# A change to a kernel

A Trainium2 kernel in Tile. Each change is traced through the code before it is run; then its result is given, and at the end why.

## The inputs

From the reference program:

~~~python
D_MODEL = 1024
BATCH = 1
SEQ = 512
DEPTH = 2
D_FF = 4 * D_MODEL
EPS = 1e-6
NEG_BIG = -1e30
M_HEADS = 4
M_DIM = D_MODEL // 16
M_WIDTH = M_HEADS * M_DIM
M_CONV = 4
M_CHUNK = 128
A_HEADS = 4
A_DIM = D_MODEL // 16
A_WIDTH = A_HEADS * 2 * A_DIM
ROT_DIM = A_DIM // 4
ROPE_THETA = 500000.0
Q_BLOCK = 128
H_HEADS = 4
H_DK = D_MODEL // 16
H_DV = D_MODEL // 16
H_WIDTH = H_HEADS * H_DV
H_CHUNK = 64
D_MIX = M_WIDTH + A_WIDTH + H_WIDTH
M_COLS = 4 * M_WIDTH + 2 * M_HEADS
A_COLS = 3 * A_WIDTH
H_COLS = 4 * H_WIDTH
D_IN = M_COLS + A_COLS + H_COLS
N_A_LAYERS = DEPTH // 2
N_B_LAYERS = DEPTH - N_A_LAYERS
D_FF_2 = ((8 * D_MODEL // 3 + 255) // 256) * 256
N_FFN_PER_LAYER = 2
POOL_WINDOWS = (2, 4, 8, 16)
POOL_GROUPS = len(POOL_WINDOWS)
POOL_GROUP_DIM = D_MODEL // POOL_GROUPS
ATTN_GROUPS = ((128, 1), (512, 4), (2048, 16))
N_ATTN_GROUPS = len(ATTN_GROUPS)
HEAD_DIM = 64
HEADS_PER_GROUP = D_MODEL // (2 * HEAD_DIM)
O_WIDTH = HEADS_PER_GROUP * HEAD_DIM
def setup_inputs(seed=0):
    out = dict(first_inputs(seed))
    for name, value in second_inputs(seed + 1).items():
        if name != "x":
            out[name + "_2"] = value
    return out
def setup_inputs(seed=0):
    import zlib
    import numpy as np
    out = dict(_drawn_inputs(seed))
    spreads = {}
    factors = {'mlstm_norm_g': 22.603,
     'diff_q_norm_g': 4.649,
     'diff_k_norm_g': 4.394,
     'diff_subln_g': 4.06,
     'hgrn_lb_param': 2.904,
     'hgrn_norm_g': 24.03,
     'kv_norm_gain_2': 61.357,
     'norm2_g': 2.84,
     'pool_scale_2': 23.56,
     'norm_gain_2': 4.376}
    for name, (base, spread) in spreads.items():
        noise = np.random.default_rng([zlib.crc32(name.encode()), seed]).standard_normal(out[name].shape)
        drawn = base * np.exp(spread * noise) if base else spread * noise
        out[name] = __import__('jax').numpy.asarray(drawn.astype(out[name].dtype))
    for name, factor in factors.items():
        out[name] = (out[name] * factor).astype(out[name].dtype)
    return out
~~~

## The kernel

This version passes the check below. Parts that the changes do not touch are left out, as marked.

~~~python
import math
from contextlib import ExitStack, contextmanager
import concourse.bass as bass
import concourse.tile as tile
from concourse import mybir
F32 = mybir.dt.float32
F32R = mybir.dt.float32r
I32 = mybir.dt.int32
U8 = mybir.dt.uint8
AF = mybir.ActivationFunctionType
OP = mybir.AluOpType
AX = mybir.AxisListType
PSUM = bass.MemoryType.PSUM
T = 512
D = 1024
KD = D // 128
KP = 4
EPS = 1e-6
NEG = -1e30
MAGIC = 1.5 * 2.0 ** 23
NATURAL = [slice(c * 128, (c + 1) * 128) for c in range(4)]
BYCLASS = [slice(r, T, 4) for r in range(4)]
FULL = slice(0, T)
HALVES = [slice(0, T // 2), slice(T // 2, T)]
LEVELS = [64, 32, 16, 8, 4, 2, 1]
# ... lines 26 to 32 stand in the diff
        self.h, self.l, self.t0 = h, l, t0
    def at(self, k, tok):
        s = slice(tok.start - self.t0, tok.stop - self.t0, tok.step)
        return self.h[:, k, s], self.l[:, k, s]
class Norm:
    def __init__(self, r, R):
        self.r, self.R, self.acc, self.last = r, R, {}, {}
def go(stream):
# ... lines 41 to 45 left out
class Side:
    def __init__(self, stream):
        self.stream, self.done, self.value = stream, False, None
    def run(self):
        self.value = yield from self.stream
        self.done = True
    def join(self):
        while not self.done:
            yield 0.5
        return self.value
def weave(stream):
    live = [[0.0, stream]]
    while live:
# ... lines 59 to 64 left out
        if isinstance(y, Side):
            live.append([e[0], y.run()])
        else:
            e[0] += y
class Kern:
    def __init__(self, ctx, tc, d):
        self.tc, self.nc, self.d = tc, tc.nc, d
        p = lambda name, **kw: ctx.enter_context(tc.tile_pool(name=name, **kw))
        self.const = p("const", bufs=1)
        self.big = p("big", bufs=SLABS)
        self.wpool = p("wpool", bufs=1)
        self.tmp = p("tmp", bufs=1)
        self.mm = p("mm", bufs=3, space=PSUM)
        self.ax = p("ax", bufs=2, space=PSUM)
        self.hx = p("hx", bufs=2, space=PSUM)
        self.hold = p("hold", bufs=1, space=PSUM)
        self.dram = p("dram", bufs=1, space=bass.MemoryType.DRAM)
    @contextmanager
    def phase(self, name):
        with self.tc.tile_pool(name=name, bufs=1) as p:
            outer, self.ph = getattr(self, "ph", None), p
            yield p
            self.ph = outer
    def tt(self, tag, n=T, dt=F32):
        return self.tmp.tile([128, T], dt, name=tag, tag=tag, bufs=TMP[tag])[:, :n]
    def small(self, tag, shape, bufs=2):
        return self.tmp.tile(list(shape), F32, name=tag, tag=tag, bufs=bufs)
    def slab(self, name, dt=F32):
        return self.big.tile([128, 8 * T], dt, name=name, tag="slab", bufs=SLABS)
    def acts(self, name):
        return self.slab(name).rearrange("p (k t) -> p k t", k=8)
    def pair(self, name):
        return Pair(*(self.slab(name + x, F32R).rearrange("p (k t) -> p k t", k=8) for x in "hl"))
    def half_pair(self, name, tok):
        v = self.slab(name, F32R).rearrange("p (x k t) -> p x k t", x=2, k=8)
        return Pair(v[:, 0], v[:, 1], tok.start)
    def ps(self):
        return self.mm.tile([128, 512], F32, name="ps_mm", tag="mm")
# ... lines 103 to 106 left out
    def aux(self):
        return self.ax.tile([128, 512], F32, name="ps_ax", tag="ax")
    def setup(self):
# ... lines 110 to 112 left out
        ji = self.tt("t_up", 128, I32)
# ... lines 114 to 141 left out
    def g2(self, l, n):
        o = (l * 6 + n) * KD
        return self.colA[:, o:o + KD]
    def colb(self, which, l=0):
        o = {"norm1": 0, "norm2": 16, "kv": 32, "pool": 40, "conv": 48, "lb": 80}[which]
        n = {"norm1": 8, "norm2": 8, "kv": 8, "pool": 8, "conv": 16, "lb": 2}[which]
        return self.colB[:, o + l * n:o + (l + 1) * n]
    def piece(self, w, rows, c0, n=256):
# ... lines 150 to 170 left out
    def gemm_f(self, w, c0, X, ks=range(8), r0=0, n=256, tok=FULL):
        nc = self.nc
        nt = tok.stop - tok.start
        nm = n // 128
        banks = [self.ps() for _ in range(nm * nt // T or 1)]
        outs = [banks[m * nt // T][:, m * nt % T:m * nt % T + nt] for m in range(nm)]
        share = nt < T
        i = 0
        for seg in self.segments(ks):
            W = self.piece(w, [r0 + k for k in seg], c0, n)
            for m, ps in enumerate(outs):
                for a, k in enumerate(seg):
                    wh, wl = (x[:, a, m * 128:m * 128 + 128] for x in (W.h, W.l))
                    xh, xl = X.at(k, tok)
                    first = i + a == 0 and not (share and m)
                    last = i + a == len(ks) - 1 and not (share and m < nm - 1)
                    nc.tensor.matmul(ps, wh, xh, start=first, stop=False)
                    nc.tensor.matmul(ps, wh, xl, start=False, stop=False)
                    nc.tensor.matmul(ps, wl, xh, start=False, stop=last)
                yield len(seg) * 3 * nt / 2400
            i += len(seg)
        return list(enumerate(outs))
    def gemm_t(self, w, c0, X, toks, n=256):
        nc = self.nc
        banks = [self.ps() for _ in range(len(toks) // 2)]
        outs = [banks[c // 2][:, (c % 2) * n:(c % 2) * n + n] for c in range(len(toks))]
        for seg in self.segments(range(KD)):
            W = self.piece(w, seg, c0, n)
            for c, (ps, tok) in enumerate(zip(outs, toks)):
                for a, k in enumerate(seg):
                    xh, xl = X.at(k, tok)
                    wh, wl = W.h[:, a, :n], W.l[:, a, :n]
                    nc.tensor.matmul(ps, xh, wh, start=c % 2 == 0 and k == 0, stop=False)
                    nc.tensor.matmul(ps, xl, wh, start=False, stop=False)
                    nc.tensor.matmul(ps, xh, wl, start=False, stop=c % 2 == 1 and k == KD - 1)
                yield len(seg) * 3 * n / 2400
        return list(enumerate(outs))
    def split(self, X, k, src, tok=FULL, g=None):
        nc = self.nc
        h, l = X.at(k, tok)
        if g is None:
            nc.scalar.activation(h, src, AF.Copy)
            nc.vector.tensor_tensor(l, src, h.bitcast(F32), op=OP.subtract)
        else:
            nc.scalar.activation(h, src, AF.Copy, scale=g)
            nc.vector.scalar_tensor_tensor(l, src, g, h.bitcast(F32), op0=OP.mult, op1=OP.subtract)
    def norm(self, name):
        return Norm(self.small("r4_" + name, (128, 4)), self.tt("R"))
    def square(self, st, k, src, tok):
        nc = self.nc
        n, t0 = tok.stop - tok.start, tok.start
        sq = self.tt("sq_acc" if k == 0 else "sq", n)
        nc.scalar.activation(sq, src, AF.Square)
        if k == 0:
            st.acc[t0] = sq
        elif k == KD - 1:
            st.last[t0] = sq
        else:
            nc.gpsimd.tensor_tensor(st.acc[t0], st.acc[t0], sq, op=OP.add)
    def rstd(self, st, tok, out, by=None, times=None):
        nc = self.nc
        ps = self.aux()
# ... lines 233 to 240 left out
        r, ps = out[:, sl], ps[:, sl]
        if by is None:
            nc.vector.tensor_scalar(v, ps, 1.0 / D, EPS, op0=OP.mult, op1=OP.add)
        else:
            nc.vector.tensor_tensor(v, ps, by[:, sl], op=OP.mult)
            nc.vector.tensor_tensor(v, v, by[:, sl], op=OP.mult)
            nc.vector.tensor_scalar(v, v, 1.0 / D, EPS, op0=OP.mult, op1=OP.add)
# ... lines 248 to 252 left out
    def spread(self, r, R, tok):
        nc = self.nc
        ps = self.aux()
        for c in range(tok.start // 128, tok.stop // 128):
            nc.tensor.matmul(ps[:, NATURAL[c]], r[:, c:c + 1].to_broadcast([128, 128]), self.ident,
                             start=True, stop=True)
        nc.scalar.activation(R[:, tok], ps[:, tok], AF.Copy)
    def feed(self, X, nm, k, gains, tok):
        src = self.h[:, k, tok]
        self.split(X, k, src, tok, gains[:, k:k + 1])
        self.square(nm, k, src, tok)
    def finish(self, nm, tok):
        self.rstd(nm, tok, nm.r)
        self.spread(nm.r, nm.R, tok)
    def load_x(self, x, nxt):
        nc = self.nc
        self.h = self.acts("h")
        raws = []
        for c in range(4):
            raw = self.wpool.tile([128, KP, 256], F32, name="w_raw", bufs=WB[0]).rearrange("p a b -> p (a b)")
            for a in range(2):
                (nc.sync, nc.scalar)[a].dma_start(raw[:, a * 512:a * 512 + 512], x[c * 128:(c + 1) * 128, a * 512:a * 512 + 512])
            raws.append(raw)
        self.setup()
        X, nm = self.pair("X"), self.norm("pre")
        for x, tok in enumerate(HALVES):
            for kk in range(0, KD, 2):
                ps = self.aux()
# ... lines 281 to 287 left out
            self.finish(nm, tok)
        return X, nm
    def store_x(self, out, tok):
        nc = self.nc
        for c in range(tok.start // 128, tok.stop // 128):
            ov = self.slab("out")
            for half in range(2):
                ps = self.aux()
                for j in range(4):
                    nc.tensor.transpose(ps[:, NATURAL[j]], self.h[:, half * 4 + j, NATURAL[c]], self.ident)
                (nc.vector.tensor_copy(ov[:, :512], ps) if half == 0 else nc.scalar.activation(ov[:, 512:1024], ps, AF.Copy))
                nc.sync.dma_start(out[c * 128:(c + 1) * 128, half * 512:half * 512 + 512], ov[:, half * 512:half * 512 + 512])
    def down(self, w, j0, n, hid, consume, first=False, last=False, tok=FULL):
        for mp in range(KD // 2):
            for m, ps in (yield from self.gemm_f(w, mp * 256, hid, range(n), j0, tok=tok)):
                consume(first, last, mp * 2 + m, ps, tok)
    def relu2_ffn(self, start, proj, w_up, w_down, gains):
        nc = self.nc
        nxt = {}
        def up(j0, hid, s, tok):
            for m, ps in (yield from self.gemm_f(w_up, j0 * 128, X, tok=tok)):
                n = tok.stop - tok.start
                t, a = self.tt("t_up", n), self.tt("t_act", n)
                nc.vector.scalar_tensor_tensor(t, ps, 0.0, R[:, tok], op0=OP.max, op1=OP.mult)
                nc.scalar.activation(a, t, AF.Square)
                self.split(hid, s + m, a, tok)
        def consume(first, last, m, ps, tok):
            hm = self.h[:, m, tok]
            nc.vector.tensor_tensor(hm, hm, ps, op=OP.add)
            if last:
                self.feed(*nxt["X"], m, gains, tok)
        def part(tok):
# ... lines 320 to 322 left out
            yield from self.down(w_down, 0, 8, hid, consume, tok=tok)
        chunks = [(j, 8) for j in range(0, 32, 8)]
        yield from start()
        X, nm = yield from proj(HALVES[0])
        R = nm.R
# ... lines 328 to 331 left out
        for j, n in chunks[1:]:
            hid = self.pair("hid")
            for s in range(0, n, 2):
                yield from up(j + s, hid, s, FULL)
            if prev:
                yield from self.down(w_down, *prev, consume)
            prev = (j, n, hid)
        nxt["X"] = (self.pair("X"), self.norm("pre"))
# ... lines 340 to 346 stand in the diff
        def up(j0, hid, s, tok):
            n = tok.stop - tok.start
            ts = []
            for m, pg in (yield from self.gemm_f(w_gate, j0 * 128, X, tok=tok)):
                t = self.tt("t_up", n)
                nc.vector.tensor_tensor(t, pg, R[:, tok], op=OP.mult)
                nc.scalar.activation(t, t, AF.Silu)
                ts.append(t)
            for m, pu in (yield from self.gemm_f(w_up, j0 * 128, X, tok=tok)):
                a = self.tt("t_act", n)
                nc.vector.tensor_tensor(a, ts[m], pu, op=OP.mult)
                self.split(hid, s + m, a, tok)
        def consume(first, last, m, ps, tok):
            fm = f[0][:, m, tok]
            if first:
                nc.scalar.activation(fm, ps, AF.Copy)
            else:
                nc.vector.tensor_tensor(fm, fm, ps, op=OP.add)
            if last:
                self.square(pn, m, fm, tok)
        chunks = [(0, 8), (8, 8), (16, 6)]
        prev = None
        for j, n in chunks:
            hid = self.pair("hid")
            steps = [(s, FULL) for s in range(0, n, 2)]
            if j == 0:
# ... lines 373 to 378 stand in the diff
                yield from self.down(w_down, *prev, consume, first=prev[0] == 0)
            prev = (j, n, hid)
        pn = self.norm("post")
        for tok in HALVES:
            yield from self.down(w_down, *prev, consume, last=True, tok=tok)
            self.postnorm(f[0], pn, gain, tok, by=nm.r, times=0.5)
            after(tok)
    def postnorm(self, f, pn, gain, tok, by=None, times=None):
        nc = self.nc
# ... lines 388 to 396 stand in the diff
        def after(tok):
            if not got:
                got["X"], got["n"] = self.pair("X"), self.norm("pre")
            for k in range(KD):
                self.feed(got["X"], got["n"], k, gains, tok)
            if finish:
                self.finish(got["n"], tok)
        return (lambda: got["X"]), (lambda: got["n"]), after
    def out_proj(self, Y, w, gain, after, ks):
        nc = self.nc
        f, pn = self.acts("f"), self.norm("post")
        for tok in HALVES:
            for mp in range(KD // 2):
                for m, ps in (yield from self.gemm_f(w, mp * 256, Y, ks, tok=tok)):
                    fm = f[:, mp * 2 + m, tok]
                    nc.scalar.activation(fm, ps, AF.Copy)
                    self.square(pn, mp * 2 + m, fm, tok)
            self.postnorm(f, pn, gain, tok)
            after(tok)
    def first_consts(self):
        nc, c = self.nc, self.ph
        z = self.tt("t_up")
# ... lines 419 to 435 left out
        for hs in LEVELS:
# ... lines 437 to 447 left out
            nc.vector.tensor_tensor(blk[:, 0:1], blk[:, 0:1], blk[:, 1:2], op=OP.add)
            tf = self.tt("t_act")
# ... lines 450 to 456 left out
    def layer_consts(self, l):
        nc, c, d = self.nc, self.ph, self.d
        def row(name, ap, n):
            t = c.tile([128, n], F32, name="row_" + name) if name else self.tt("t_act", n)
            nc.gpsimd.dma_start(t, ap.to_broadcast([128, n]))
# ... lines 462 to 476 left out
        pr = self.tt("t_up", 128).rearrange("p (a d) -> p a d", a=2)
# ... lines 478 to 480 left out
        nc.vector.tensor_reduce(sm, pr, axis=AX.X, op=OP.add)
        nc.scalar.activation(sm, sm, AF.Exp)
        nc.vector.tensor_tensor(self.lam, sm[:, 0:1], sm[:, 1:2], op=OP.subtract)
        nc.vector.tensor_scalar(self.lam, self.lam, init, None, op0=OP.add)
        if l:
            p0, p1 = self.colb("lb", 0), self.colb("lb", 1)
# ... lines 487 to 500 left out
    def first_mixers(self, l, X, nm, gains):
        nc, d = self.nc, self.d
        self.layer_consts(l)
        W, Wo = d["w_in"][l], d["w_out"][l]
# ... lines 505 to 512 left out
        qk = self.slab("s_qk").rearrange("p (x k t) -> p x k t", x=2, k=4)
        order = [6, 7, 0, 1, 2, 3, 4, 5]
        got = []
        def heads(hds, tok):
            for hd in hds:
                yield from self.diff_head(hd, tok, qk[:, 0], qk[:, 1], v, mix[:, :, 256:768])
        yield from self.hgrn(l, W, X, nm, s1)
        H = Side(self.hgrn_heads(s1, s4, mix[:, :, 768:1024]))
        yield H
        am, em = yield from self.mlstm(l, W, X, nm, s2, mq)
        M = Side(self.mlstm_heads(am, em, s2, mq, mix[:, :, 0:256]))
        yield M
        sides = [H, M]
        for mp in range(2):
# ... lines 527 to 538 left out
        def proj(tok):
# ... lines 540 to 543 left out
            Y = self.half_pair("Y", tok)
# ... lines 545 to 589 left out
        for t, c0 in zip(og, (3336, 768)):
# ... lines 591 to 599 left out
    def mlstm(self, l, W, X, nm, s2, qk):
        nc, ph = self.nc, self.ph
        r, R = nm.r, nm.R
        cw = self.colb("conv", l)
        v1 = s2[:, 1024:2064].rearrange("p (c h d) -> p c h d", c=4, d=65)
        M = s2[:4, 3088:3600]
        gt = self.tt("sq")
        for _, ps in (yield from self.gemm_f(W, [(1024, 32, 0), (1028, 32, 32), (1060, 64, 64)], X, n=128)):
# ... lines 608 to 614 left out
        nc.scalar.activation(e, e, AF.Exp, scale=-1.0)
# ... lines 616 to 620 left out
        nc.vector.tensor_tensor_scan(M, one, a, 0.0, op0=OP.mult, op1=OP.max)
        nc.vector.tensor_tensor(b, b, M, op=OP.add)
# ... lines 623 to 631 left out
        for mp in range(2):
            for m, ps in (yield from self.gemm_f(W, mp * 256, X)):
                kt = mp * 2 + m
# ... lines 635 to 646 left out
        for c, ps in (yield from self.gemm_t(W, 512, X, NATURAL)):
            nc.scalar.activation(v1[:, c, :, 0:64], ps.rearrange("p (h d) -> p h d", d=64), AF.Copy,
                                 scale=r[:, c:c + 1])
        return am, em
    def mlstm_heads(self, am, em, s2, qk, mix):
        nc = self.nc
        v1 = s2[:, 1024:2064].rearrange("p (c h d) -> p c h d", c=4, d=65)
        M = s2[:4, 3088:3600]
        for hd in range(4):
# ... lines 656 to 678 left out
            den = self.small("m_den", (128, 4))
# ... lines 680 to 685 left out
    def hgrn(self, l, W, X, nm, s1):
        nc, ph = self.nc, self.ph
        r, R = nm.r, nm.R
        q, k, B = (s1[:, i * 1024:i * 1024 + 1024].rearrange("p (m t) -> p m t", m=2) for i in range(3))
        v = s1[:, 3072:].rearrange("p (c x) -> p c x", c=4)
        for tok in HALVES:
# ... lines 692 to 694 left out
        for m, ps in (yield from self.gemm_f(W, 2824, X)):
# ... lines 696 to 729 left out
        for c, ps in (yield from self.gemm_t(W, 3080, X, NATURAL)):
            nc.scalar.activation(v[:, c], ps, AF.Copy, scale=r[:, c:c + 1])
    def hgrn_heads(self, s1, s4, mix):
        nc, ph = self.nc, self.ph
# ... lines 734 to 746 left out
        for m in range(2):
            qm, km, Bm, A = qs[:, m], ks[:, m], Bs[:, m], As[:, m]
            qk = self.tt("hE")
# ... lines 750 to 824 left out
    def diff_qkv(self, mp, W, X, nm, qk, v, room):
        nc = self.nc
        r = nm.r
        for x, c0, g in ((0, 1032, self.q_g), (1, 1544, self.k_g)):
            y = room[:, :, mp * 256:mp * 256 + 256]
            for c, ps in (yield from self.gemm_t(W, c0 + mp * 256, X, NATURAL)):
                nc.scalar.activation(y[:, c], ps, AF.Copy, scale=r[:, c:c + 1])
            ss = self.squares64(y)
            rr = self.small("rr16", (128, 16))
            self.mean_rstd(rr, ss, 64)
            for c in range(4):
                yc = y[:, c].rearrange("p (h d) -> p h d", d=64)
                nc.vector.tensor_tensor(yc, yc, rr[:, c * 4:c * 4 + 4, None].to_broadcast([128, 4, 64]), op=OP.mult)
                nc.gpsimd.tensor_tensor(yc, yc, g[:, None, :].to_broadcast([128, 4, 64]), op=OP.mult)
            y4 = y.rearrange("p c (h d) -> p c h d", d=64)
            y1, y2 = y4[:, :, :, 0:8], y4[:, :, :, 8:16]
            tb = self.tt("t_act").rearrange("p (i c h d) -> p i c h d", i=4, c=4, h=4)
            cb = self.rcos[:, :, None, :].to_broadcast([128, 4, 4, 8])
            sb = self.rsin[:, :, None, :].to_broadcast([128, 4, 4, 8])
# ... lines 844 to 846 left out
            nc.vector.tensor_tensor(y2, tb[:, 2], tb[:, 3], op=OP.add)
            for b in range(2):
                ps = self.aux()
                for c in range(4):
                    nc.tensor.transpose(ps[:, NATURAL[c]], y[:, c, b * 128:b * 128 + 128], self.ident)
                nc.scalar.activation(qk[:, x, mp * 2 + b], ps, AF.Copy)
        for c, ps in (yield from self.gemm_t(W, 2056 + mp * 256, X, NATURAL)):
            nc.scalar.activation(v[:, c, mp * 256:mp * 256 + 256], ps, AF.Copy, scale=r[:, c:c + 1])
    def diff_head(self, hd, tok, qT, kT, v, mix):
# ... lines 856 to 858 left out
        for i in range(i0, i0 + 2):
            n = (i + 1) * 128
            p = [self.ph.tile([128, T], F32, name=f"a_p{x}", bufs=2) for x in range(2)]
            st = self.small("a_st", (128, 2, 2))
            for x in range(2):
                hp = slice(x * 64, x * 64 + 64)
                ps = (self.aux, self.aux2)[x]()
                nc.tensor.matmul(ps[:, :n], qT[hp, hd, NATURAL[i]], kT[hp, hd, :n], start=True, stop=True)
                dg = ps[:, n - 128:n]
                nc.vector.tensor_tensor(dg, dg, self.m_own, op=OP.add)
                nc.vector.tensor_reduce(st[:, x, 0:1], ps[:, :n], axis=AX.X, op=OP.max)
                nc.vector.tensor_scalar(st[:, x, 0:1], st[:, x, 0:1], -1.0, None, op0=OP.mult)
                nc.scalar.activation(p[x][:, :n], ps[:, :n], AF.Exp, bias=st[:, x, 0:1], accum_out=st[:, x, 1:2])
            dn = self.small("a_dn", (128, 2))
# ... lines 873 to 876 left out
            pt = self.aux()
            for j in range(i + 1):
                nc.tensor.transpose(pt[:, NATURAL[j]], p[0][:, NATURAL[j]], self.ident)
            at = self.ph.tile([128, T], F32, name="a_t", bufs=2)
            nc.scalar.activation(at[:, :n], pt[:, :n], AF.Copy)
            for j in range(i + 1):
                nc.tensor.matmul(po[:, NATURAL[i - i0]], at[:, NATURAL[j]], v[:, j, hd * 128:hd * 128 + 128],
                                 start=j == 0, stop=j == i)
            yield COST["D"][i0 > 0]
        sq = self.ph.tile([128, T], F32, name="a_t", bufs=2)[:, :256]
        s2 = self.small("a_s2", (128, 2))
        r2 = self.small("a_r2", (128, 2))
        nc.scalar.activation(sq, po[:, :256], AF.Square)
        nc.vector.tensor_reduce(s2, sq.rearrange("p (c d) -> p c d", c=2), axis=AX.X, op=OP.add)
        self.mean_rstd(r2, s2, 128)
        for c in range(2):
            nc.vector.scalar_tensor_tensor(mix[:, i0 + c, hd * 128:hd * 128 + 128], po[:, NATURAL[c]], r2[:, c:c + 1],
                                           self.s_g, op0=OP.mult, op1=OP.mult)
    def rope_tables(self, c, positions, inv_freq):
        nc = self.nc
        pi = self.tt("t_up", dt=I32)
        nc.gpsimd.dma_start(pi, positions.to_broadcast([128, T]))
        inv = c.tile([128, 2], F32, name="inv_freq")
        nc.gpsimd.dma_start(inv, inv_freq)
        ang = self.tt("t_act")
        nc.vector.tensor_copy(ang, pi)
        nc.vector.tensor_scalar(ang, ang, inv[:, 0:1], None, op0=OP.mult)
        for unit, bits, parts in ((2 * math.pi * 4096, 7, 6), (2 * math.pi, 11, 4)):
            k = self.tt("sq")
            nc.vector.tensor_scalar(k, ang, 1.0 / unit, MAGIC, op0=OP.mult, op1=OP.add)
            nc.vector.tensor_scalar(k, k, MAGIC, None, op0=OP.subtract)
            rest = unit
            for _ in range(parts):
# ... lines 910 to 912 left out
                nc.vector.scalar_tensor_tensor(ang, k, -part, ang, op0=OP.mult, op1=OP.add)
        nc.vector.tensor_scalar(ang, ang, math.pi, -math.pi, op0=OP.min, op1=OP.max)
        ab = self.tt("sq")
        nc.vector.tensor_scalar(ab, ang, -1.0, None, op0=OP.mult)
        nc.vector.tensor_tensor(ab, ab, ang, op=OP.max)
        halfpi = c.tile([128, 1], F32, name="halfpi")
        nc.vector.memset(halfpi, math.pi / 2)
        self.cos = c.tile([128, T], F32, name="cos_t")
        self.sin = c.tile([128, T], F32, name="sin_t")
# ... lines 922 to 969 stand in the diff
        jm = self.tt("t_up", 128)
        self.m_own, self.m_prev, self.m_16 = (ph.tile([128, 128], F32, name="m_" + n) for n in ("own", "prev", "cls"))
        nc.vector.memset(jm, 0.0)
        for m, pat, cm in ((self.m_own, [[-1, 128]], 1), (self.m_prev, [[1, 128]], -1)):
            nc.gpsimd.affine_select(m, jm, pattern=pat, base=0, channel_multiplier=cm, compare_op=OP.is_ge, fill=NEG)
        nc.vector.memset(self.m_16, NEG)
        v = self.m_16.rearrange("p (a b) -> p a b", b=4)
        mod = self.small("mod4", (128, 4))
        sel = self.small("sel4", (128, 32))
        nc.vector.tensor_reduce(mod, self.ident.rearrange("p (a b) -> p b a", b=4), axis=AX.X, op=OP.max)
        ow = self.m_own.rearrange("p (a b) -> p a b", b=4)
# ... lines 981 to 1014 stand in the diff
        for half in range(2):
            ps = self.aux2()
            s = self.tt("t_up")
            p = self.tt("t_act")
            neg = self.small("neg2", (128, 2), 4)
            cols = []
            n = 0
            for i in (2 * half, 2 * half + 1):
                s0 = i - 1 if g == 0 and i else i
                w = (i + 1 - s0) * 128
                cols.append((i, s0, n, w))
                nc.tensor.matmul(ps[:, n:n + w], qt[hp, hd // 2, NATURAL[i]], kt[hp, hd // 2, s0 * 128:s0 * 128 + w],
                                 start=True, stop=True)
                f = rq[:, i:i + 1]
                own = self.m_16 if g == 2 else self.m_own
                if w == 256:
                    nc.vector.scalar_tensor_tensor(s[:, n:n + 128], ps[:, n:n + 128], f, self.m_prev, op0=OP.mult, op1=OP.add)
                o = n + w - 128
# ... lines 1033 to 1043 stand in the diff
            pt = self.tt("sq")
            nc.scalar.activation(pt[:, :n], pt_ps[:, :n], AF.Copy)
            for i, s0, o, w in cols:
                nb = w // 128
# ... lines 1048 to 1054 stand in the diff
    def reorder(self, src, out, n, back):
        nc = self.nc
        frm, to = (NATURAL, BYCLASS) if back else (BYCLASS, NATURAL)
        ps = self.aux()
        for c in range(4):
            nc.tensor.transpose(ps[:n, NATURAL[c]], src[:, c], self.ident)
        rows = self.tt("t_up")[:n]
        if back:
            nc.vector.tensor_copy(rows, ps[:n])
        else:
            nc.vector.tensor_copy(rows.rearrange("p (j r) -> p r j", r=4), ps[:n].rearrange("p (r j) -> p r j", r=4))
        pt = self.aux()
# ... lines 1067 to 1084 stand in the diff
            nc.vector.tensor_tensor(F[:, :, g], nat[:, :, g, 0], M, op=OP.subtract)
        nc.scalar.activation(F, F, AF.Exp)
        for g in range(3):
            if g == 0:
                nc.vector.tensor_tensor(den, F[:, :, g], nat[:, :, g, 1], op=OP.mult)
            else:
                nc.vector.tensor_tensor(t, F[:, :, g], nat[:, :, g, 1], op=OP.mult)
                nc.vector.tensor_tensor(den, den, t, op=OP.add)
# ... lines 1093 to 1114 stand in the diff
        P = self.pair("P")
        rc = self.small("rc", (128, 16))
        nc.gpsimd.iota(rc, pattern=[[1, 16]], base=1, channel_multiplier=0, allow_small_or_imprecise_dtypes=True)
# ... lines 1118 to 1126 stand in the diff
            w = 2 << g
            for m, u in enumerate(us[g]):
                s = u
                for j in range(g + 1):
                    n = 1 << j
                    s2 = self.ph.tile([128, T], F32, name="p_s", bufs=3)
                    nc.vector.tensor_copy(s2[:, :n], s[:, :n])
                    nc.vector.tensor_tensor(s2[:, n:], s[:, n:], s[:, :T - n], op=OP.add)
                    s = s2
                e = self.small("p_e", (128, 16))
                nc.vector.tensor_tensor(e[:, :w], s[:, :w], rc[:, :w], op=OP.mult)
                nc.vector.scalar_tensor_tensor(s[:, w:], s[:, w:], 1.0 / w, u[:, w:], op0=OP.mult, op1=OP.subtract)
                nc.vector.tensor_tensor(s[:, :w], e[:, :w], u[:, :w], op=OP.subtract)
                self.split(P, g * 2 + m, s)
        def mix(g):
            for m, ps in (yield from self.gemm_f(w_group.rearrange("g c d -> (g c) d"), 0, P, range(g * 2, g * 2 + 2))):
                k = g * 2 + m
                self.split(Y, k, ps, FULL, scale[:, k:k + 1])
        for tok in HALVES:
# ... lines 1146 to 1149 left out
        yield from enter(1, FULL)
        pool(1)
        yield from mix(3)
        yield from enter(0, FULL)
# ... lines 1154 to 1156 left out
        return Y
    def run(self, out):
        weave(self.steps(out))
    def steps(self, out):
        d = self.d
        out = out.rearrange("b t d -> (b t) d")
        X, nm = self.load_x(d["x"].rearrange("b t d -> (b t) d"), lambda: self.colb("norm1", 0))
        with self.phase("first"):
            self.first_consts()
            for l in range(2):
                halves = yield from self.first_mixers(l, X, nm, self.colb("norm2", l))
                X, nm = yield from self.relu2_ffn(*halves, d["w_up"][l], d["w_down"][l],
                                       self.colb("norm1", 1) if l == 0 else self.g2(0, 0))
        with self.phase("rope") as rope:
            self.rope_tables(rope, d["positions_2"], d["inv_freq"])
# ... lines 1172 to 1183 stand in the diff
                if l == 0:
# ... lines 1185 to 1190 stand in the diff
_INS = [
    "x", "norm1_g", "w_in", "mlstm_conv_w", "mlstm_gate_b", "mlstm_norm_g", "diff_q_norm_g", "diff_k_norm_g",
    "diff_lambda", "diff_subln_g", "hgrn_lb_param", "hgrn_norm_g", "w_out", "norm2_g", "w_up", "w_down",
    "positions_2", "norm_gain_2", "ffn_w_gate_2", "ffn_w_up_2", "ffn_w_down_2", "pool_w_in_2", "pool_w_group_2",
    "pool_scale_2", "pool_w_out_2", "kv_norm_gain_2", "w_k_2", "w_v_2", "attn_w_q_2", "attn_w_o_2",
]
def _tables():
    import numpy as np
# ... lines 1199 to 1204 left out
    ang = np.arange(T, dtype=f)[:, None] * inv8[None, :]
    return {"inv_freq": inv_freq, "rope_cos": np.cos(ang).astype(f), "rope_sin": np.sin(ang).astype(f)}
def kernel(**inputs):
# ... lines 1208 to 1216 left out
    out = nc.dram_tensor("out_0", (1, T, D), F32, kind="ExternalOutput").ap()
    with tile.TileContext(nc, schedule_with_timeline_sim=True) as tc, ExitStack() as ctx:
        Kern(ctx, tc, d).run(out)
    r = run_bass_kernel_spmd(nc, [arrays], core_ids=[0])
    return r.results[0]["out_0"]
~~~

## The check

Each version is built for the chip and then run in the instruction-level simulator with its race detector on. The run must end, and the outputs must be finite and agree with the reference within bounds. A version can fail by a data race, a semaphore race, a deadlock, NaN or inf, wrong values, a read of memory that it has not written, or a refusal by the build. The simulator fills memory that was never written with NaN and refuses most reads of bytes that still belong to an earlier tile. Tile gives a tile its slot at its first write; tiles of one tag take their slots in the order in which the code first writes them, while other ready work may be reordered; a deadlock over slots is found when the kernel is built.

## Change 1, to the kernel above

~~~diff
--- before.py
+++ after.py
@@ -26,7 +26,7 @@
 SLABS = 8
 WB = (3, 2, 2)
 EARLY = (0, 2)
-COST = {"H": 4.5, "M": 3.0, "D": (4.0, 7.0)}
+COST = {"T": 4.0, "H": 4.5, "M": 3.0, "D": (4.0, 7.0)}
 TMP = {"t_up": 3, "t_act": 2, "sq": 2, "sq_acc": 2, "R": 2, "hE": 3}
 class Pair:
     def __init__(self, h, l, t0=0):
@@ -340,7 +340,7 @@
         yield from self.down(w_down, *prev, consume, last=True)
         self.finish(nxt["X"][1], FULL)
         return nxt["X"]
-    def swiglu_ffn(self, X, nm, w_gate, w_up, w_down, gain, after):
+    def swiglu_ffn(self, X, nm, w_gate, w_up, w_down, gain, after, beside=None):
         nc = self.nc
         R = nm.R
         f = [None]
@@ -373,6 +373,8 @@
                 steps = [(s, tok) for tok in HALVES for s in EARLY] + [x for x in steps if x[0] not in EARLY]
             for s, tok in steps:
                 yield from up(j + s, hid, s, tok)
+            if j == chunks[-1][0] and beside:
+                beside()
             if prev:
                 if f[0] is None:
                     f[0] = self.acts("f")
@@ -388,9 +390,9 @@
         self.rstd(pn, tok, pn.r, by=by, times=times)
         self.spread(pn.r, pn.R, tok)
         for k in range(KD):
-            t = self.tt("t_up", tok.stop - tok.start)
+            t = f[:, k, tok]
             hk = self.h[:, k, tok]
-            nc.vector.scalar_tensor_tensor(t, f[:, k, tok], gain[:, k:k + 1], pn.R[:, tok], op0=OP.mult, op1=OP.mult)
+            nc.vector.scalar_tensor_tensor(t, t, gain[:, k:k + 1], pn.R[:, tok], op0=OP.mult, op1=OP.mult)
             nc.vector.tensor_tensor(hk, hk, t, op=OP.add)
     def deferred(self, gains, finish=True):
         got = {}
@@ -922,48 +924,44 @@
         nc.scalar.activation(self.cos, ab, AF.Sin, bias=halfpi, scale=-1.0)
         nc.scalar.activation(self.sin, ang, AF.Sin)
         nc.vector.tensor_scalar(self.sin, self.sin, inv[:, 1:2], None, op0=OP.mult)
-    def qk_proj(self, W, X, cos, sin, g, dst):
-        nc = self.nc
-        for mp in range(2):
-            for m, ps in (yield from self.gemm_f(W, g * 512 + mp * 256, X)):
-                xs = self.tt("t_up")
-                t = self.tt("t_act")
-                for q in range(4):
-                    o = q ^ 1
-                    nc.scalar.activation(xs[32 * q:32 * q + 32], ps[32 * o:32 * o + 32], AF.Copy)
-                nc.vector.tensor_tensor(t, ps, cos, op=OP.mult)
-                nc.vector.tensor_tensor(xs, xs, sin, op=OP.mult)
-                out = dst[:, mp * 2 + m]
-                if g:
-                    out = out.rearrange("p (r j) -> p j r", r=4)
-                    t, xs = (a.rearrange("p (j r) -> p j r", r=4) for a in (t, xs))
-                nc.vector.tensor_tensor(out, t, xs, op=OP.add)
-    def v_proj(self, W, X, rn, rc, g, dst):
-        nc = self.nc
-        for mp in range(2):
-            for c, ps in (yield from self.gemm_t(W, g * 512 + mp * 256, X, BYCLASS if g else NATURAL)):
-                r = (rc if g else rn)[:, c:c + 1]
-                nc.scalar.activation(dst[:, c, mp * 256:mp * 256 + 256], ps, AF.Copy, scale=r)
+    def qk_proj(self, W, X, cos, sin, c0, dst, g):
+        nc = self.nc
+        for m, ps in (yield from self.gemm_f(W, c0, X)):
+            xs = self.tt("t_up")
+            t = self.tt("t_act")
+            for q in range(4):
+                o = q ^ 1
+                nc.scalar.activation(xs[32 * q:32 * q + 32], ps[32 * o:32 * o + 32], AF.Copy)
+            nc.vector.tensor_tensor(t, ps, cos, op=OP.mult)
+            nc.vector.tensor_tensor(xs, xs, sin, op=OP.mult)
+            out = dst[:, m]
+            if g:
+                out = out.rearrange("p (r j) -> p j r", r=4)
+                t, xs = (a.rearrange("p (j r) -> p j r", r=4) for a in (t, xs))
+            nc.vector.tensor_tensor(out, t, xs, op=OP.add)
+    def v_proj(self, W, X, r, c0, dst, g):
+        for c, ps in (yield from self.gemm_t(W, c0, X, BYCLASS if g else NATURAL)):
+            self.nc.scalar.activation(dst[:, c], ps, AF.Copy, scale=r[:, c:c + 1])
     def spill(self, name):
         t = self.dram.tile([128, KD, T], F32, name=name)
         self.nc.gpsimd.dma_start(t, self.h)
         return t
+    def kv_norm(self, ph, nm):
+        nc = self.nc
+        self.k_r = [ph.tile([128, 4], F32, name=f"k_r{x}") for x in range(2)]
+        nc.vector.tensor_copy(self.k_r[0], nm.r)
+        self.by_class(nm.r, self.k_r[1])
+        self.k_cos = ph.tile([128, T], F32, name="k_cos")
+        self.k_sin = ph.tile([128, T], F32, name="k_sin")
+        nc.vector.tensor_tensor(self.k_cos, self.cos, nm.R, op=OP.mult)
+        nc.vector.tensor_tensor(self.k_sin, self.sin, nm.R, op=OP.mult)
     def kv_source(self, h_kv, gains):
-        nc = self.nc
-        hk = self.acts("h_back")
-        nc.gpsimd.dma_start(hk, h_kv)
-        X, nm = self.pair("X"), self.norm("pre")
+        X = self.pair("X")
         for k in range(KD):
-            self.split(X, k, hk[:, k], FULL, gains[:, k:k + 1])
-            self.square(nm, k, hk[:, k], FULL)
-        self.finish(nm, FULL)
-        rc = self.small("r4_cls", (128, 4))
-        self.by_class(nm.r, rc)
-        cos = self.ph.tile([128, T], F32, name="cos_k")
-        sin = self.ph.tile([128, T], F32, name="sin_k")
-        nc.vector.tensor_tensor(cos, self.cos, nm.R, op=OP.mult)
-        nc.vector.tensor_tensor(sin, self.sin, nm.R, op=OP.mult)
-        return X, nm.r, rc, cos, sin
+            t = self.tt("t_up")
+            self.nc.gpsimd.dma_start(t, h_kv[:, k])
+            self.split(X, k, t, FULL, gains[:, k:k + 1])
+        return X
     def attn_consts(self):
         nc = self.nc
         ph = self.ph
@@ -981,34 +979,51 @@
         for b in range(4):
             nc.vector.tensor_scalar(sel, mod[:, b:b + 1].to_broadcast([128, 32]), -1.0, -NEG, op0=OP.add, op1=OP.mult)
             nc.vector.tensor_tensor(v[:, :, b], ow[:, :, b], sel, op=OP.min)
-    def dilated_mixer(self, h_kv, X, nm, kv_gains, w_q, w_k, w_v):
+    def dilated_mixer(self, Xk, X, nm, w_q, w_k, w_v):
         nc, ph = self.nc, self.ph
         self.attn_consts()
-        Xk, rn, rc, kcos, ksin = self.kv_source(h_kv, kv_gains)
         rq = [self.small(f"rq{i}", (128, 4)) for i in range(2)]
-        nc.vector.tensor_scalar(rq[0], nm.r, 0.125, None, op0=OP.mult)
-        self.by_class(rq[0], rq[1])
         saved = self.spill("h_mid")
-        vo = [self.slab("s_vo"), None]
         md = [ph.tile([128, 4, 2, 8], F32, name=f"att_md{g}") for g in range(3)]
-        O = []
-        for g in range(3):
-            qk = self.slab("s_qk").rearrange("p (x k t) -> p x k t", x=2, k=4)
-            if g == 2:
-                vo[1] = self.slab("s_vo")
-            v = vo[g // 2][:, (g % 2) * 2048:(g % 2) * 2048 + 2048].rearrange("p (c x) -> p c x", c=4)
-            yield from self.qk_proj(w_k, Xk, kcos, ksin, g, qk[:, 1])
-            yield from self.v_proj(w_v, Xk, rn, rc, g, v)
-            yield from self.qk_proj(w_q, X, self.cos, self.sin, g, qk[:, 0])
-            for hd in range(8):
-                yield from self.attn_head(g, hd, qk[:, 0], qk[:, 1], v, md[g], rq[g > 0])
-            O.append(v)
-        Y = self.pair("Y")
-        self.attn_join(O, md, Y)
+        Y = self.slab("Y", F32R).rearrange("p (x k t) -> p x k t", x=2, k=4)
+        Y = Pair(Y[:, 0], Y[:, 1])
+        last = None
+        for mp in range(2):
+            vo = [self.slab("s_vo"), None]
+            O, sides = [], []
+            for g in range(3):
+                if (3 * mp + g) % 2 == 0:
+                    s_qk = self.slab("s_qk")
+                o = (3 * mp + g) % 2 * 2048
+                qk = s_qk[:, o:o + 2048].rearrange("p (x k t) -> p x k t", x=2, k=2)
+                v = vo[0][:, g * 1024:g * 1024 + 1024].rearrange("p (c x) -> p c x", c=4)
+                c0 = g * 512 + mp * 256
+                yield from self.qk_proj(w_k, Xk, self.k_cos, self.k_sin, c0, qk[:, 1], g)
+                yield from self.v_proj(w_v, Xk, self.k_r[g > 0], c0, v, g)
+                if not (mp or g):
+                    nc.vector.tensor_scalar(rq[0], nm.r, 0.125, None, op0=OP.mult)
+                    self.by_class(rq[0], rq[1])
+                yield from self.qk_proj(w_q, X, self.cos, self.sin, c0, qk[:, 0], g)
+                O.append(v)
+                def heads(g, mp, qk, v):
+                    for hd in range(4):
+                        yield from self.attn_head(g, hd, qk[:, 0], qk[:, 1], v, md[g], mp * 4 + hd, rq[g > 0])
+                sides.append(Side(heads(g, mp, qk, v)))
+                yield sides[-1]
+            def join(sides, mp, O):
+                for side in sides:
+                    yield from side.join()
+                self.attn_join(mp, O, md, Y)
+            last = Side(join(sides, mp, O))
+            if mp == 0:
+                yield last
+                first = last
+        yield from first.join()
+        yield from last.run()
         self.h = self.acts("h")
         nc.gpsimd.dma_start(self.h, saved)
         return Y
-    def attn_head(self, g, hd, qt, kt, v, md, rq):
+    def attn_head(self, g, hd, qt, kt, v, md, col, rq):
         nc = self.nc
         hp = slice((hd % 2) * 64, (hd % 2) * 64 + 64)
         po = self.held()
@@ -1033,11 +1048,11 @@
                 nc.vector.scalar_tensor_tensor(s[:, o:o + 128], ps[:, o:o + 128], f, own, op0=OP.mult, op1=OP.add)
                 n += w
             for a, (i, s0, o, w) in enumerate(cols):
-                m = md[:, i, 0, hd:hd + 1]
+                m = md[:, i, 0, col:col + 1]
                 nc.vector.tensor_reduce(m, s[:, o:o + w], axis=AX.X, op=OP.max)
                 nc.vector.tensor_scalar(neg[:, a:a + 1], m, -1.0, None, op0=OP.mult)
                 nc.scalar.activation(p[:, o:o + w], s[:, o:o + w], AF.Exp, bias=neg[:, a:a + 1],
-                                     accum_out=md[:, i, 1, hd:hd + 1])
+                                     accum_out=md[:, i, 1, col:col + 1])
             pt_ps = self.aux()
             for o in range(0, n, 128):
                 nc.tensor.transpose(pt_ps[:, o:o + 128], p[:, o:o + 128], self.ident)
@@ -1048,7 +1063,7 @@
                 for b in range(nb):
                     nc.tensor.matmul(po[:, i * 64:i * 64 + 64], pt[:, o + b * 128:o + b * 128 + 128],
                                      v[:, s0 + b, hd * 64:hd * 64 + 64], start=b == 0, stop=b == nb - 1)
-            yield 2.0
+            yield COST["T"]
         nc.vector.tensor_copy(v[:, :, hd * 64:hd * 64 + 64], po[:, :256].rearrange("p (i d) -> p i d", i=4))
     def by_class(self, r, out):
         self.reorder(r[:, :, None], out[:, :, None], 1, True)
@@ -1067,18 +1082,17 @@
         for c in range(4):
             nc.tensor.transpose(pt[:, c * n:c * n + n], rows[:, to[c]], self.ident[:n, :n])
         nc.vector.tensor_copy(out, pt[:, :4 * n].rearrange("p (c x) -> p c x", c=4))
-    def attn_join(self, O, md, Y):
+    def attn_join(self, mp, O, md, Y):
         nc, ph = self.nc, self.ph
-        both = ph.tile([128, 4, 2, 16], F32, name="both")
+        md = [m[:, :, :, mp * 4:mp * 4 + 4] for m in md]
+        new = lambda name, *s: ph.tile([128, *s], F32, name="att_" + name, bufs=2)
+        both = new("both", 4, 2, 2, 4)
         for g in (1, 2):
-            nc.vector.tensor_copy(both[:, :, g - 1], md[g].rearrange("p c a h -> p c (a h)"))
-        nat = ph.tile([128, 4, 3, 2, 8], F32, name="nat")
+            nc.vector.tensor_copy(both[:, :, g - 1], md[g])
+        nat = new("nat", 4, 3, 2, 4)
         nc.vector.tensor_copy(nat[:, :, 0], md[0])
-        self.reorder(both.rearrange("p c g x -> p c (g x)"), nat[:, :, 1:].rearrange("p i g a h -> p i (g a h)"), 32, False)
-        M = ph.tile([128, 4, 8], F32, name="att_M")
-        F = ph.tile([128, 4, 3, 8], F32, name="att_F")
-        den = ph.tile([128, 4, 8], F32, name="att_den")
-        t = ph.tile([128, 4, 8], F32, name="att_t")
+        self.reorder(both.rearrange("p c g a h -> p c (g a h)"), nat[:, :, 1:].rearrange("p i g a h -> p i (g a h)"), 16, False)
+        M, F, den, t = new("M", 4, 4), new("F", 4, 3, 4), new("den", 4, 4), new("t", 4, 4)
         nc.vector.tensor_tensor(M, nat[:, :, 0, 0], nat[:, :, 1, 0], op=OP.max)
         nc.vector.tensor_tensor(M, M, nat[:, :, 2, 0], op=OP.max)
         for g in range(3):
@@ -1093,22 +1107,22 @@
         nc.vector.reciprocal(den, den)
         for g in range(3):
             nc.vector.tensor_tensor(F[:, :, g], F[:, :, g], den, op=OP.mult)
-        Fc = ph.tile([128, 4, 2, 8], F32, name="att_Fc")
-        self.reorder(F[:, :, 1:].rearrange("p c g h -> p c (g h)"), Fc.rearrange("p c g h -> p c (g h)"), 16, True)
+        Fc = new("Fc", 4, 2, 4)
+        self.reorder(F[:, :, 1:].rearrange("p c g h -> p c (g h)"), Fc.rearrange("p c g h -> p c (g h)"), 8, True)
         v = lambda a, c: a[:, c].rearrange("p (h d) -> p h d", d=64)
         for c in range(4):
             for g in range(3):
                 f = F[:, c, 0] if g == 0 else Fc[:, c, g - 1]
-                nc.vector.tensor_tensor(v(O[g], c), v(O[g], c), f[:, :, None].to_broadcast([128, 8, 64]), op=OP.mult)
+                nc.vector.tensor_tensor(v(O[g], c), v(O[g], c), f[:, :, None].to_broadcast([128, 4, 64]), op=OP.mult)
             nc.vector.tensor_tensor(O[1][:, c], O[1][:, c], O[2][:, c], op=OP.add)
-        for k in range(4):
-            ps = self.ps()
+        for k in range(2):
+            ps = self.aux()
             ks = slice(k * 128, k * 128 + 128)
             for i in range(4):
                 nc.tensor.matmul(ps[:, NATURAL[i]], O[0][:, i, ks], self.ident, start=i == 0, stop=False)
             for r in range(4):
                 nc.tensor.matmul(ps[:, BYCLASS[r]], O[1][:, r, ks], self.ident, start=False, stop=r == 3)
-            self.split(Y, k, ps)
+            self.split(Y, mp * 2 + k, ps)
     def pool_mixer(self, X, nm, w_in, w_group, scale):
         nc = self.nc
         R = nm.R
@@ -1118,9 +1132,10 @@
         nc.vector.reciprocal(rc, rc)
         Y = self.pair("Y")
         us = {}
+        ub = self.acts("s_u")
         def enter(g, tok):
             if g not in us:
-                us[g] = [self.ph.tile([128, T], F32, name="p_u", bufs=4) for _ in range(2)]
+                us[g] = [ub[:, g * 2 + m] for m in range(2)]
             for m, ps in (yield from self.gemm_f(w_in, g * 256, X, tok=tok)):
                 nc.vector.tensor_tensor(us[g][m][:, tok], ps, R[:, tok], op=OP.mult)
         def pool(g):
@@ -1172,12 +1187,14 @@
             for l in range(2):
                 ffn = lambda i: (d["ffn_w_gate_2"][l, i], d["ffn_w_up_2"][l, i], d["ffn_w_down_2"][l, i])
                 X2, n2, after = self.deferred(self.g2(l, 2))
-                yield from self.swiglu_ffn(X, nm, *ffn(0), self.g2(l, 1), after)
+                Xk = []
+                yield from self.swiglu_ffn(X, nm, *ffn(0), self.g2(l, 1), after,
+                                           (lambda: Xk.append(self.kv_source(h_kv, self.colb("kv")))) if l else None)
                 with self.phase("mixer"):
                     if l == 0:
                         Y = yield from self.pool_mixer(X2(), n2(), d["pool_w_in_2"][0], d["pool_w_group_2"][0], self.colb("pool"))
                     else:
-                        Y = yield from self.dilated_mixer(h_kv, X2(), n2(), self.colb("kv"), d["attn_w_q_2"][0], d["w_k_2"], d["w_v_2"])
+                        Y = yield from self.dilated_mixer(Xk[0], X2(), n2(), d["attn_w_q_2"][0], d["w_k_2"], d["w_v_2"])
                     X4, n4, after = self.deferred(self.g2(l, 4))
                     yield from self.out_proj(Y, (d["pool_w_out_2"] if l == 0 else d["attn_w_o_2"])[0], self.g2(l, 3), after,
                                   [6, 7, 4, 5, 2, 3, 0, 1] if l == 0 else range(4))
@@ -1185,6 +1202,7 @@
                     X6, n6, after = self.deferred(self.g2(1, 0))
                     yield from self.swiglu_ffn(X4(), n4(), *ffn(1), self.g2(l, 5), after)
                     X, nm = X6(), n6()
+                    self.kv_norm(rope, nm)
                     h_kv = self.spill("h_kv")
                 else:
                     yield from self.swiglu_ffn(X4(), n4(), *ffn(1), self.g2(l, 5), lambda tok: self.store_x(out, tok))
~~~

### Trace

1. Hunks in order.
   - `COST` gains `"T": 4.0`, a weaving cost.
   - `swiglu_ffn` gains `beside`, called after the last chunk's `up` passes.
   - `postnorm` scales `f` in place instead of into `t_up`.
   - `qk_proj` and `v_proj` do one 256-column block per call.
   - `kv_norm` is new: `k_r0`, `k_r1`, `k_cos`, `k_sin` in the rope pool. `kv_source` now yields a pair only, through `t_up`.
   - `dilated_mixer` loops over two head groups with `Side` streams; `Y` becomes one slab; `s_qk` and `s_vo` are packed.
   - `attn_head` takes `col` and yields `COST["T"]`.
   - `attn_join` works per `mp`, with `bufs=2` tiles and `aux` banks.
   - `pool_mixer` puts `us` in one slab `s_u`.
   - `steps` builds `Xk` and calls `kv_norm`.

2. `postnorm`: `t = f[:, k, tok]`, then `scalar_tensor_tensor(t, t, gain..., pn.R...)`. Input and output are the same pattern, so no element is displaced. Is the raw `f` wanted afterwards? `square(pn, m, fm, tok)` read it earlier, and the other half of `f` is disjoint. In `swiglu_ffn` the final `down` for the second half touches only that `tok`. Nothing else reads the scaled half, so this closes.

3. Slabs in the `l = 1` first FFN, of 8. At chunk 16 before `beside`: `h` 1, `X` 2, hid(8) 2, hid(16) 2, `f` 1 = 8. `beside()` comes after the last `up`, so every reader of `X` is already in the code, and `Xk` takes its two slots. `down(*prev)` then ends hid(8), and `after` takes those two for the deferred `X`: `h` 1, hid(16) 2, `f` 1, `Xk` 2, `X` 2 = 8. Each first write waits only on earlier code. No cycle.

4. `kv_source`: `t = self.tt("t_up")`, DMA from `h_kv[:, k]`, then `split`. The DMA is fp32 to fp32, [128, 512]. Is `h_kv` bound when the lambda runs? It is passed only if `l`, and `l == 0` ends with `h_kv = self.spill("h_kv")`. The three `t_up` slots turn over as each split ends.

5. `kv_norm(rope, nm)` follows `X, nm = X6(), n6()`. Does this norm equal the removed one? The old code squared `hk`, reloaded from `h_kv`, the spill of this same `h`. `feed` squares `src = self.h[:, k, tok]` without gains, and `deferred` with `finish=True` calls `finish` for both halves. So `nm.r` and `nm.R` are the same numbers and are written before the copies. The kv gain still enters through `split`. The names `k_r`, `k_cos`, `k_sin` are set in `l = 0` and read in `l = 1`, with the rope pool open throughout.

6. Space: 4 KiB for `k_cos` and `k_sin` moves from the mixer to the rope pool. In the pool mixer that adds 4 KiB while `p_u` (4 × 2 KiB) leaves. In the attention mixer the sum is unchanged to within small tiles, since the join tiles are half as wide with two buffers. No growth worth summing.

7. `pool_mixer` slabs: `h` 1, `X` 2, `P` 2, `Y` 2, `s_u` 1 = 8, exactly full. The FFN's `f` and hid end in earlier code. `out_proj` then needs `f` after `X`, `P` and `s_u` have had their last reads. Index `g * 2 + m` runs 0 to 7 in `k=8`. Does pooling overwrite `u`? `s` is replaced by `s2` for every `g`, as `range(g + 1)` is never empty. Closed.

8. Shapes in `dilated_mixer`. `qk` is 2·2·512 = 2048 words at `o` = 0, 2048, 0, 2048, 0, 2048. New slabs come at index 0, 2 and 4: A holds (0,0),(0,1), B holds (0,2),(1,0), C holds (1,1),(1,2). `v` ends at word 3072 of 4096. `c0 = g * 512 + mp * 256` matches the old columns. Local heads 0 to 3 give `hd // 2` in {0, 1} and `hd * 64` up to 192 of 256. `col = mp * 4 + hd` fills `md` 0 to 7. `Y` is 2·4·512 = 4096 words, and `out_proj` uses `range(4)`; `mp * 2 + k` fills all four. `heads` receives `g, mp, qk, v` as arguments, so later trips do not alter them.

9. Weave times show the code order. One `gemm_f` costs 2·8·3·512/2400 = 10.24, and `gemm_t` 4·8·3·256/2400 = 10.24, so a group costs 30.72. A side costs 4 heads × 2 × 4.0 = 32. Lines of `weave` are left out; the shown clocks suggest that the least clock runs first. Sides of mp 0 then span 30.72 to 62.72, 61.44 to 93.44 and 92.16 to 124.16. The first join runs near 124.2 to 124.7.

10. Slab order in the mixer. `h` is freed by its spill, leaving `Xk` 2 and `X` 2. First writes: A, `s_vo` 0, B (about 71.7), `s_vo` 1 (about 112.6): 8 in all. Then `Y` (near 124.5): could it wait on later code? A's readers end at 93.44, so A's slot serves. C is first written near 133.1: B is still read until 154.9, but `s_vo` 0 has its last read inside the first `attn_join`, already issued. C takes that slot. If C waited on later heads, its evacuations could hold both `t_act` slots and close a cycle; this order avoids that. The reloaded `h` comes after `last.run()`, with `Xk` and `X` finished.

11. The single hold bank. `po = self.held()`; the body of `held` is left out, but pool `hold` has `bufs=1`. Side (0,1) starts at 61.44 and writes its first `po`, while side (0,0) issues its last copy out at 62.72. Does this stop? At 61.44 both halves of the older head are issued (54.72 and 58.72); only `nc.vector.tensor_copy(v[...], po[...])` remains. It needs none of the new head's slots, and ready work may be reordered past the waiting matmul. The new head holds just one `sq` slot while it waits. The same 1.28 overlap recurs at 92.16 and 122.88, and again in mp 1. No cycle.

12. `attn_join`: `md` slices are [128,4,2,4], `both` [4,2,2,4], `nat` [4,3,2,4]. `reorder` with 16 and 8 merges contiguous inner dims: `nat[:, :, 1:]` gives 16 words, `F[:, :, 1:]` gives 8. Broadcast [128,4,64] fits `v(O[g], c)`. mp 1 heads write `md` columns 4 to 7 while the join reads 0 to 3, so they are disjoint. `O[0..2]` are slices of that `mp`'s own `s_vo`, and all three sides are joined first. The accumulation in `aux` has one `start` per bank: the Trainium skill's PSUM page states that the first matmul clears the whole bank's bits, later ones overwrite where clear and add where set. The four natural blocks fill all columns, then the class blocks add. Each tile has its own bank.

13. `rq` is computed in trip (0,0) before its heads start, from `nm.r` of the deferred norm; `by_class` fills `rq[1]` before group 1 reads it. `k_r[g > 0]` matches the natural and class orders of `gemm_t`.

14. The riskiest access is slab C's first write into a full pool. The completed first `attn_join`, whose `Side.join` precedes it in woven order, releases `s_vo` 0 and closes it. The overlapping `hold` tile is next, closed by the independent copy-out. No fault found in values, shapes or bytes; residual risk is a slot deadlock from the omitted weave lines. The forecast is a pass.

Verdict before the run: it passes the check (chance of passing: 82 in 100).

### Result

The version passed the check.

## Why change 1 passed

A near version read memory that it had not written, or went out of bounds:

~~~text
RuntimeError: Attempt to read data for sbuf tensor att_md2_23350 (id: 2788) accessed memory that's potentially conflicting with
  - p_s_16599 (line 1147, 
~~~

From that version to this one:

~~~diff
--- before.py
+++ after.py
@@ -1006,8 +1006,8 @@
                 yield from self.qk_proj(w_q, X, self.cos, self.sin, c0, qk[:, 0], g)
                 O.append(v)
-                def heads(g, qk, v):
+                def heads(g, mp, qk, v):
                     for hd in range(4):
                         yield from self.attn_head(g, hd, qk[:, 0], qk[:, 1], v, md[g], mp * 4 + hd, rq[g > 0])
-                sides.append(Side(heads(g, qk, v)))
+                sides.append(Side(heads(g, mp, qk, v)))
                 yield sides[-1]
             def join(sides, mp, O):
~~~

The statistics columns are what the near version broke. `attn_head` writes `md[:, i, 0, col:col + 1]` and `accum_out=md[:, i, 1, col:col + 1]`, with `col` from `mp * 4 + hd`, while the join reads `m[:, :, :, mp * 4:mp * 4 + 4]`. The heads run as a `Side` after the main stream has moved on, so `mp` must keep its value per side. `def heads(g, mp, qk, v)`, started by `Side(heads(g, mp, qk, v))`, does that.

In the near version `mp` was a free name, looked up at each head. By the printed costs, group 1 of the first pass issues its last head at 85.44, before the loop reaches `mp = 1` near 92.16. Group 2 starts at 92.16, and its heads 1 to 3 follow from 100.16, so at least those three go to columns 5 to 7. The first join still reads 0 to 3.

The message fits: `att_md2` is read where memory still belongs to an earlier `p_s` tile. `nc.vector.tensor_copy(both[:, :, g - 1], md[g])` reads group 1 first, and group 1 is not the tile named. That copy is the likely reader, as the message excerpt does not name it. The rule, that most reads of bytes that still belong to an earlier tile are refused, comes from the check. Python's late lookup of a free name is visible in the code.

On a chip. No chip run of this version is shown, and a pass in the simulator leaves that open.

The trace in hindsight. The forecast was right. Step 8 decided it: "`heads` receives `g, mp, qk, v` as arguments, so later trips do not alter them." Step 12 supplied the other half, writes to columns 4 to 7 against reads of 0 to 3. Recounted: 10.24 per projection, 30.72 per group, 32 per side, eight slabs at each full point.

Step 14 ranked slab C and the `hold` bank as riskiest; the near version broke at the `md` columns instead. Step 9 rested on left-out `weave` lines and step 11 on the left-out body of `held`. The pass settles that the slab order and the `hold` overlap do not deadlock in this build.

To carry over. When a loop hands generators to a weaver that resumes them after the loop variable has moved on, check that every loop variable used for an index is passed as an argument, and that the reader's columns match those written.
